# A change to a kernel

A Trainium2 kernel in raw Bass. Each change is traced through the code before it is run; then its result is given, and at the end why.

## The inputs

From the reference program:

~~~python
D_MODEL = 2048
BATCH = 1
SEQ = 512
DEPTH = 2
DEC_BATCH = 8
DEC_SEQ = 1
PAST_LEN = 512
PAGE_SIZE = 128
N_A = DEPTH // 2
N_B = DEPTH - N_A
D_POOL = D_MODEL
POOL_WINDOWS = (2, 4, 8, 16)
N_POOL_GROUPS = len(POOL_WINDOWS)
POOL_GROUP = D_POOL // N_POOL_GROUPS
POOL_BUF = max(POOL_WINDOWS) - 1
HEAD_DIM = 128
N_HEADS = D_MODEL // HEAD_DIM
N_KV = 4
GROUP_REP = N_HEADS // N_KV
D_ATT = N_HEADS * HEAD_DIM
D_KV = N_KV * HEAD_DIM
N_BRANCH = 3
CMP_LEN = 32
CMP_STRIDE = 16
SLC_BLOCK = 64
N_SEL = 8
WINDOW = 512
N_BUCKETS = 32
MAX_DISTANCE = 128
Q_BLOCK = 32
RMS_EPS = 1e-6
SCALE = HEAD_DIM ** -0.5
NEG_INF = -1e30
FORCE_SCORE = 1e9
kernel_name = 'yoco_pool_nsa_decode_step'
~~~

The reference program's inputs, by name, type and shape:

~~~text
x_prompt: float32 [1, 512, 2048]
x_sample: float32 [8, 1, 2048]
state_pool: float32 [1, 8, 15, 2048]
cache_k_cmp: float32 [40, 128, 4, 128]
cache_v_cmp: float32 [40, 128, 4, 128]
cache_k_slc: float32 [40, 128, 4, 128]
cache_v_slc: float32 [40, 128, 4, 128]
state_k_win: float32 [8, 512, 4, 128]
state_v_win: float32 [8, 512, 4, 128]
page_table: int32 [8, 4]
c_prompt: float32 [1, 2048]
c_sample: float32 [8, 2048]
g_norm: float32 [2, 2048]
w_ada: float32 [2, 2048, 6144]
b_ada: float32 [2, 6144]
w_in_a: float32 [1, 2048, 4096]
w_grp: float32 [1, 4, 512, 512]
pool_scale: float32 [1, 2048]
w_out_a: float32 [1, 2048, 2048]
g_kv: float32 [2048]
w_kv: float32 [2048, 3072]
pe_k: float32 [32, 128]
w_ck1: float32 [4096, 128]
w_ck2: float32 [128, 128]
pe_v: float32 [32, 128]
w_cv1: float32 [4096, 128]
w_cv2: float32 [128, 128]
rel_bias: float32 [32, 16]
w_in_b: float32 [1, 2048, 8240]
w_out_b: float32 [1, 2048, 2048]
g_final: float32 [2048]
~~~

## The kernel

This version passes the check below. Parts that the changes do not touch are left out, as marked.

~~~python
from contextlib import ExitStack
import numpy as np
import concourse.bass as bass
from concourse import mybir
F32 = mybir.dt.float32
F32R = mybir.dt.float32r
I32 = mybir.dt.int32
ALU = mybir.AluOpType
ACT = mybir.ActivationFunctionType
AX = mybir.AxisListType
P = 128
DM = 2048
KT = DM // P
TP, TS = 512, 8
T = TP + TS
HT = T // 2
# ... lines 17 to 86 left out
            self.base, self.n = self.start + i * self.per, 0
            body(i)
            assert self.n == self.per
    def ended(self, turns):
        self.base, self.n = self.start + turns * self.per, 0
def looped(eng, own, turns, body, head=1, tail=0):
    for i in range(head):
        own.turn(i, body)
    if turns > head + tail:
        with eng.Fori(head, turns - tail) as i:
            own.turn(i, body)
    for i in range(turns - tail, turns):
        own.turn(i, body)
    own.ended(turns)
Q_U, Q_Z, Q_MIX, Q_OA, Q_KV, Q_G, Q_P, Q_H, Q_OB = 0, 8, 16, 18, 26, 38, 39, 67, 83
D_U, D_Z, D_MIX, D_OA, D_KV, D_G, D_H, D_OB = 0, 8, 16, 24, 32, 44, 45, 61
Q_END = 91
P_0 = 4 * Q_P
N_PAIR, N_PROD = 16, 7
assert P_0 + N_PAIR * N_PROD == 4 * Q_H
# ... lines 107 to 113 stand in the diff
def ada_tile_at(n):
    s, r = divmod(n, SEC)
    if n < N_FIRST:
        return s, r // KT, r % KT, n % RING0, n // RING0 + 1
    return s, r // KT, r % KT, RING0 + (n - N_FIRST) % RING, (n - N_FIRST) // RING + 1
TILES = [0, 5, 5, 5, 5, 6, 5, 5, 6, 5, 5, 6, 6, 0, 0, 0]
def tiles_of_set(n):
    return range(sum(TILES[:n]), sum(TILES[:n + 1]))
def rows_of_set(n):
    return range(2 * n, 2 * n + 2) if n < 10 else range(0)
def bias_of_set(n):
    return {10: range(0, 3), 11: range(3, 6)}.get(n, range(0))
def squares_of_set(n):
# ... lines 127 to 137 stand in the diff
    A = ins
    (y_prompt, y_sample, pool_p, k_cmp_p, v_cmp_p, k_slc_p, v_slc_p, k_win_p, v_win_p,
     pool_s, k_cmp_s, v_cmp_s, k_slc_s, v_slc_s, k_win_s, v_win_s) = outs
    with ExitStack() as ctx:
        def sem(name):
            return ctx.enter_context(nc.semaphore(name))
        def dram(name, shape):
            return nc.dram_tensor(name, shape, F32, kind="Internal").ap()
        BASE = 16512
        cursor = [BASE]
        def place(name, shape, dt=F32):
            n = int(np.prod(shape[1:])) * 4
            t = nc.alloc_sbuf_tensor_at(name, list(shape), dt, offset=cursor[0])
            cursor[0] += (n + 31) // 32 * 32
            return t
        RAW = [place(f"raw{i}", [P, 4, 256]) for i in range(4)]
        HI = [place(f"w_hi{i}", [P, 4, 256], F32R) for i in range(2)]
        LO = [place(f"w_lo{i}", [P, 4, 256], F32R) for i in range(2)]
        CON = place("consts", [P, NCONST])
        MODT = place("modT", [P, 2 * ML, NC])
# ... lines 158 to 168 left out
        X = place("x", [P, KT, T])
# ... lines 170 to 278 left out
        P1C = place("product1_copy", [P, HT])
        P5C = place("product5_copy", [P, HT])
# ... lines 281 to 285 left out
        RB = [place(f"block{i}", [P, 8, P]) for i in range(5)]
# ... lines 287 to 298 left out
        U2 = place("u2", [P, HT])
# ... lines 300 to 364 left out
        S = [bank(f"work{i}") for i in range(3)]
# ... lines 366 to 381 left out
        hi_ready = sem("hi_ready")
        lo_ready = sem("lo_ready")
        w_used = sem("w_used")
# ... lines 385 to 391 left out
        dve_set = sem("dve_set")
# ... lines 393 to 395 left out
        s_cz = sem("pool_zeros")
# ... lines 397 to 410 left out
        h_ready = sem("h_ready")
# ... lines 412 to 439 left out
        cw1 = sem("hidden_done")
# ... lines 441 to 447 left out
        t_sums = sem("t_sums_ready")
        s_sum = sem("s_sums_ready")
# ... lines 450 to 491 left out
        def halves(ap):
            return [ap[:, 0:HT], ap[:, HT:T]]
# ... lines 494 to 505 left out
        def _(sp):
            o = Own(sp, None)
            def load(q, j, src, n=256):
                wait(sp, lo_ready, 4 * q + j - 3)
                sp.dma_start(RAW[j][:, :, 0:n], src).then_inc(raw_full[j], 16)
# ... lines 511 to 570 left out
            for j in range(4):
                sp.wait_ge(lo_ready, 4 * (Q_G - 1) + j + 1)
                w_c1(W1P, 0, s_cwp, j, 4)
            sp.wait_ge(w_used, 4 * Q_G - 1)
            w_c1(W1P, 1, s_cwp, 0, 4)
            w_c1(W1P, 1, s_cwp, 2, 4)
            sp.wait_ge(w_used, 4 * Q_G)
            w_c1(W1P, 1, s_cwp, 1, 4)
            w_c1(W1P, 1, s_cwp, 3, 4)
            for n in range(25, 30):
                sp.wait_ge(tm_ready, n + 1)
                rows = P if n < 29 else TS
                dst = kv_out_p[5][(n - 25) * P:(n - 24) * P] if n < 29 else kv_out_s[5]
                sp.dma_start(dst, TM[n % 4][0:rows, :]).then_inc(tm_last[min(n - 25, 1)], 16)
            sp.wait_ge(cw1, 17)
            for j in range(4):
                load(Q_G, j, cols(w_b, j, 4 * DM, 48), 48)
            def block_load(q, role, k0, c0):
                at = (q % 2) * DM + (q // 2) * 256 + c0
                sp.dma_start(RB[role][:, :, :], w_b.rearrange("(k p) n -> p k n", p=P)[:, k0:k0 + 8, at:at + P]).then_inc(raw_full[role], 16)
# ... lines 591 to 609 stand in the diff
                    pair_store(q - 1, 0)
            def head_tables(i, hh):
                wait(sp, a_done, 6 * i + (hh - 1))
                h = lambda w: w[bass.ds(i, 1)] if not isinstance(i, int) else w[i:i + 1]
                src = h(pair_scr[0])[:, :, TP * hh:TP * hh + TP].rearrange("o p n -> (o p) n")
                sp.dma_start(QS[:, hh, :], src).then_inc(head_in[hh], 16)
                wait(sp, negm, 6 * i + (hh - 1))
                at = 2 * i + hh
                src = (b_scr[bass.ds(at, 1)] if not isinstance(at, int) else b_scr[at:at + 1]).rearrange("o p n -> (o p) n")
                sp.dma_start(BH[:, hh, :], src).then_inc(head_in[hh], 16)
            def heads(i):
                first = isinstance(i, int) and i == 0
                for k in range(8):
                    if first and k == 0:
                        sp.wait_ge(s_sum, 4 * N_PAIR - 1)
                    load(Q_H + 2 * i + k // 4, k % 4, cols(w_b, k % 4, (2 + k // 4) * DM + i * 256))
                    if k == 3 and first:
                        sp.wait_ge(w_used, 4 * Q_H - 2)
                        sp.wait_ge(s_bscr, 16 * (NH // 4))
                        for c in range(2):
                            sp.wait_ge(st_out[c], 16 * (N_PAIR - 1))
                    if k == 2 and not first:
                        head_tables(i, 0)
                    if k == 3:
                        if first:
                            head_tables(i, 0)
                        head_tables(i, 1)
                    if k == 3 and first:
                        pair_store(N_PAIR - 1, 1)
                        pair_store(N_PAIR - 1, 0)
                        for c in range(2):
                            sp.wait_ge(st_out[c], 16 * N_PAIR)
            looped(sp, o, N_TURN, heads)
            page_of = [[sp.value_load(PTAB[0:1, bass.ds(b * NPG + t, 1)], min_val=0, max_val=A["cache_k_slc"].shape[0] - 1)
                        for t in range(NPG)] for b in range(TS)]
            def sample_set(n):
                i, b, kind = n % NSET, n % TS, n // TS
                if n < 5:
                    sp.wait_ge(w_used, 4 * (Q_OB - 1) + (1, 1, 2, 3, 4)[n])
                elif n < NSET:
                    sp.wait_ge(c_done, 48)
                    sp.wait_ge(dve_set, SET_HEADS)
# ... lines 652 to 682 left out
        def _(pool):
# ... lines 684 to 696 left out
            nc.gpsimd.memset(CTF[:, :, :], 0.0).then_inc(s_cz, 1)
            nc.gpsimd.memset(PEZ[:, :, :, :], 0.0).then_inc(s_cz, 1)
# ... lines 699 to 703 left out
            def apply(a):
                l = a
                for k in range(KT):
                    pool.wait_ge(tn_ready, KT * a + k + 1)
                    wait(pool, h_ready, 2 * KT * a + k - 2)
                    tn, hf = TN[k % 2][:, TP:T], (X[:, k, :] if a else HF[k % 3])[:, TP:T]
# ... lines 710 to 733 left out
            for c in range(4):
                pool.wait_ge(w_used, 4 * (Q_U + c + 1) + 2)
                pool.dma_start(x_scr[:, 4 * c * T:4 * (c + 1) * T], flat(X[:, 4 * c:4 * c + 4, :])).then_inc(s_x0, 16)
# ... lines 737 to 743 left out
            for g, w in enumerate(WINDOWS):
                for k in range(4 * g, 4 * g + 4):
# ... lines 746 to 755 left out
                    last = nc.gpsimd.tensor_tensor(u, s_[:, 16:16 + TP], u, ALU.subtract)
# ... lines 757 to 761 left out
            for c in range(4):
                pool.wait_ge(acc_free, 2 * (D_MIX + 2 * c + 2))
                pool.dma_start(flat(X[:, 4 * c:4 * c + 4, :]), x_scr[:, 4 * c * T:4 * (c + 1) * T]).then_inc(s_x1[c], 16)
# ... lines 765 to 768 left out
                               bass.AP(tensor=g_scr.tensor, offset=at, ap=[[0, TS], [2 * GLEN, REP], [1, 513]])).then_inc(s_bds, 16)
            for n in range(NH // 4):
                pool.wait_ge(w_used, 4 * Q_OA + 8 + 4 * n)
                pool.dma_start(b_scr[4 * n:4 * n + 4], bass.AP(tensor=g_scr.tensor, offset=4 * n * 2 * GLEN + P,
                                                               ap=[[2 * GLEN, 4], [-1, P], [1, 512]])).then_inc(s_bscr, 16)
            def kv_rows(i):
                for t in range(5):
                    n = 5 * i + t
                    if n < 2 * TS:
                        c, b = divmod(n, TS)
                        pool.dma_start((k_win_s, v_win_s)[c][b, 0:TP - 1], A[("state_k_win", "state_v_win")[c]][b, 1:TP]).then_inc(s_copy, 16)
                    pool.wait_ge(tm_ready, n + 1)
                    rows = P if t < NT else TS
                    dst = kv_out_p[i][t * P:(t + 1) * P] if t < NT else kv_out_s[i]
                    if i < 2 and t < NT:
                        dst = kv_out_p[i].rearrange("(n l) c -> l n c", l=CS_)[4 * t:4 * t + 4]
                    pool.dma_start(dst, TM[n % 4][0:rows, :]).then_inc(tm_out[n % 4], 16)
            pool.wait_ge(h_ready, 2 * KT)
            pool.dma_start(x_scr, flat(X[:, :, :])).then_inc(s_xs, 16)
            for i in range(5):
                kv_rows(i)
# ... lines 790 to 804 stand in the diff
                for i in range(2):
                    pool.wait_ge(s_co[kv][i], 16 * 4)
            for s in range(4):
                pool.wait_ge(tm_out[s], 16 * len([n for n in range(25) if n % 4 == s]))
            for i in range(2):
                pool.wait_ge(tm_last[i], 16 * (1, 4)[i])
            def gates_out():
                pool.wait_ge(acc_free, 2 * (D_G + 1))
                for br in range(NBR):
                    for g in range(NKV):
                        pool.dma_start(bass.AP(tensor=gd_scr.tensor, offset=br * P + g * 32, ap=[[1, REP], [4, TS]]),
                                       GF[br * NH + g * REP:br * NH + g * REP + REP, TP:T],
                                       allow_slow_non_contiguous=True).then_inc(s_gd, 16)
                pool.wait_ge(s_gd, 16 * 12)
            gates_out()
            pool.wait_ge(s_vcp, 16)
            def group_of(i):
                return i // 2
            def v_load(i):
                g = group_of(i)
# ... lines 825 to 839 left out
            pool.wait_ge(st_out[0], 16 * (N_PAIR - 1))
            pool.wait_ge(st_out[1], 16 * (N_PAIR - 1))
            z_load(0)
            pool.wait_ge(st_added, 5 * (N_PAIR - 1) + 4)
            vc_load(0)
            def heads(i):
                first, last_turn = isinstance(i, int) and i == 0, isinstance(i, int) and i == N_TURN - 1
                for u in range(6):
# ... lines 848 to 864 left out
                    if u == 2 and first:
                        for c in range(2):
                            pool.wait_ge(st_out[c], 16 * N_PAIR)
                        pool.wait_ge(st_added, 5 * N_PAIR)
                        pool.dma_start(KCS[:, :, :], kcs_scr.rearrange("b p n -> p b n")).then_inc(s_cin[0], 16)
                    if u == 3 and not last_turn:
# ... lines 871 to 876 left out
            nc.gpsimd.memset(PX[:, :], 0.0).then_inc(s_cz, 1)
# ... lines 878 to 882 left out
            for n in range(2 * TS):
# ... lines 884 to 887 left out
                if n == 2:
                    pool.wait_ge(dve_set, SET_HEADS)
# ... lines 890 to 900 left out
            pool.dma_start(flat(X[:, :, :]), x_scr).then_inc(s_xb, 16)
# ... lines 902 to 905 left out
        def _(act):
            o = Own(act, None)
            def hi(q, j, fewer=0):
                act.wait_ge(raw_full[j], 16 * (q + (1 - fewer)))
                wait(act, w_used, 4 * q + j - 1)
                n = P if isinstance(q, int) and q == Q_G else 256
                nc.scalar.activation(HI[j % 2][:, :, 0:n], RAW[j][:, :, 0:n], ACT.Copy).then_inc(hi_ready, 1)
# ... lines 913 to 916 left out
            def square(r, k, slot):
# ... lines 918 to 921 left out
                nc.scalar.activation(to[:, :], dyn(X, k).rearrange("p o t -> p (o t)"), ACT.Square).then_inc(sq_ready, 1)
# ... lines 923 to 925 left out
            def rms(r):
                act.wait_ge(stat_done, r + 1)
                bank, to = (S, RMS) if r else (D, RSTD)
                for half in range(2):
                    last = nc.scalar.activation(to[:, half * HT:(half + 1) * HT], bank[half][:, 0:HT], ACT.Sqrt,
                                                scale=1.0 / DM, bias=CON[:, C_EPS:C_EPS + 1])
                last.then_inc(rms_ready, 1)
            def hidden(n, kv, out, bank=2):
                act.wait_ge(cw1, n + 1)
                wait(act, cw2, n - 1)
                nc.scalar.activation(out[kv][:, :], (S[2] if bank == 2 else D[3])[:, 0:NKV * NCMP], ACT.Silu, bias=PEC[:, kv:kv + 1]).then_inc(csr, 1)
            def pages_out(n, slot, used=None):
                if used is None:
                    wait(act, cw1, n - 1)
# ... lines 940 to 967 left out
            def apply(a):
                l = a
                for k in range(KT + 1):
                    if k < KT:
                        act.wait_ge(tn_ready, KT * a + k + 1)
                        wait(act, h_ready, 2 * KT * a + k - 2)
                        nc.scalar.activation((X[:, k, :] if a else HF[k % 3])[:, 0:TP], TN[k % 2][:, 0:TP], ACT.Identity,
                                             scale=AMOD[:, l, k, 0:1], bias=MODT[:, ML * l + k, 0:1]).then_inc(hf_ready, 1)
                    if k and a < 2:
                        act.wait_ge(hf_ready, KT * a + k)
                        act.wait_ge(hfs_ready, KT * a + k)
                        if a == 1:
                            act.wait_ge(w_used, 4 * (Q_G - 1) + (k - 1) // 4 + 1)
                        nc.scalar.activation(HH[:, k - 1, :], X[:, k - 1, :] if a else HF[(k - 1) % 3][:, :], ACT.Copy).then_inc(hhi_ready, 1)
# ... lines 982 to 987 left out
                    if a == 1 and k == 2:
                        hi(Q_G - 1, 3)
# ... lines 990 to 996 left out
            def evac(dst, mm):
                for half, h in enumerate(halves(dst)):
                    last = nc.scalar.activation(h, D[2 * mm + half][:, 0:HT], ACT.Copy)
# ... lines 1000 to 1015 left out
            def z_pairs(i):
# ... lines 1017 to 1023 left out
                for mm in range(2):
                    dense_tile(Q_Z + i, D_Z + i, mm)
                    for half, h in enumerate(halves(dyn(ZS, 2 * i + mm).rearrange("p o t -> p (o t)"))):
                        last = nc.scalar.activation(h, D[2 * mm + half][:, 0:HT], ACT.Silu)
# ... lines 1028 to 1057 left out
            def kv_hi(k):
                act.wait_ge(w_used, 4 * (Q_OA + 7) + k // 4 + 1)
                act.wait_ge(acc_free, 2 * D_OA + k + 1)
                nc.scalar.activation(HH[:, k, :], X[:, k, :], ACT.Copy, scale=vec(2, k)).then_inc(hhi_ready, 1)
# ... lines 1062 to 1070 left out
            for k in range(8, 12):
                kv_hi(k)
            hi(Q_KV, 1)
            for k in range(12, 14):
                kv_hi(k)
            squares(1, 7)
            for k in range(14, 16):
                kv_hi(k)
            hi(Q_KV, 2)
            rms(1)
            hi(Q_KV, 3)
            hi(Q_KV + 1, 0)
            def kv_pair(i):
                for qq, j in ahead(Q_KV + i):
                    if not (i == 11 and j in (0, 3)):
                        hi(qq, j)
            for i in range(1, 12):
                kv_pair(i)
            act.wait_ge(amod, 2)
            act.wait_ge(s_xs, 16)
# ... lines 1091 to 1097 stand in the diff
                    for s in range(4):
                        act.wait_ge(tm_out[s], 16 * len([m for m in range(25) if m % 4 == s]))
                    for s in range(2):
                        act.wait_ge(tm_last[s], 16 * (1, 4)[s])
                else:
                    act.wait_ge(t_sums, (1, 3, 4, 2)[n])
                k0, at = ((0, 0), (8, HT), (8, 0), (0, HT))[n]
                nc.scalar.activation(TH[:, k0:k0 + 8, at:at + HT], X[:, k0:k0 + 8, at:at + HT], ACT.Copy).then_inc(hhi_ready, 1)
            def block_hi(p):
                q, s = divmod(p, N_PROD)
                if s in (S_P1, S_P4, S_P2):
                    act.wait_ge(raw_full[PROD_ROLE[s]], 16 * (Q_P + q + 1))
                else:
                    act.wait_ge(s_sum, 4 * q + {S_P5: 1, S_P6: 2, S_P7: 3, S_P3: 4}[s])
                act.wait_ge(w_used, P_0 + max(p - 2, 0 if p else -4))
                nc.scalar.activation(HB[slot_of(p)][:, :, :], RB[PROD_ROLE[s]][:, :, :], ACT.Copy).then_inc(hi_ready, 1)
            def shaped(q):
                return dict(func=ACT.Silu) if q % 2 else dict(func=ACT.Copy, scale=SCALE)
            def pair_out(q, c):
                act.wait_ge(st_added, 5 * q + (5, 4)[c])
                at = (HT, 0)[c]
# ... lines 1119 to 1122 left out
            hi(Q_G, 0)
            hi(Q_G, 1)
            hi(Q_G, 2)
            t_hi(0)
            hi(Q_G, 3)
# ... lines 1128 to 1130 left out
            act.wait_ge(w_used, 4 * (Q_G + 1))
            for half in range(2):
                last = nc.scalar.activation(GF[:, half * HT:(half + 1) * HT], D[2 + half][0:48, 0:HT], ACT.Sigmoid)
# ... lines 1134 to 1136 left out
            for p in range(N_PROD * N_PAIR):
                q, s = divmod(p, N_PROD)
                if s in (S_P1, S_P5):
                    act.wait_ge(w_used, P_0 + p + 1)
                    wait(act, st_added, 5 * (q - 1) + 4)
                    nc.scalar.activation((P1C, P5C)[s][:, :], D[s][:, 0:HT], ACT.Copy).then_inc(st_copied, 1)
                    if s == S_P1 and q:
                        pair_out(q - 1, 0)
                elif s == S_P2:
                    if q == N_PAIR - 1:
                        hi(Q_H, 0, FEWER)
                    act.wait_ge(w_used, P_0 + p + 1)
# ... lines 1149 to 1151 left out
                    nc.scalar.activation(STG[0][:, 0:HT], D[0][:, 0:HT], **shaped(q)).then_inc(st_copied, 1)
                    pair_out(q, 1)
                if p + 3 < N_PROD * N_PAIR:
# ... lines 1155 to 1157 left out
            pair_out(N_PAIR - 1, 0)
# ... lines 1159 to 1179 left out
                        last = nc.scalar.activation(PTH[:, at:at + w], S[b][:, 0:w], ACT.Copy)
                        last.then_inc(pt_ready, 1)
            def z_out(i, b, mm):
                dense_tile(Q_H + 2 * i + b, D_H + 2 * i + b, mm)
                wait(act, y_add, 4 * i)
                for half in range(2):
                    nc.scalar.activation(ZB[:, b + 1, mm, half * HT:(half + 1) * HT], D[2 * mm + half][:, 0:HT], ACT.Silu)
                to = dyn(SZD[:, b + 1], 2 * i + mm).rearrange("p o b -> p (o b)")
                nc.scalar.activation(to, D[2 * mm + 1][:, TP - HT:HT], ACT.Silu).then_inc(acc_free, 1)
            def heads(i):
                first, last_turn = isinstance(i, int) and i == 0, isinstance(i, int) and i == N_TURN - 1
                def quarters(ks):
                    for k in ks:
                        hi(Q_H + 2 * i + k // 4, k % 4, FEWER)
                for u in range(6):
                    if u == 1:
                        act.wait_ge(vcg_in, 16 * (i + 1))
                        nc.scalar.activation(VCGH[:, :], VCG[:, :], ACT.Copy).then_inc(vh_ready, 1)
                    if u == 3:
                        act.wait_ge(vg_in, 32 * (i + 1))
# ... lines 1200 to 1206 stand in the diff
                            z_out(i, 0, 0)
# ... lines 1208 to 1217 stand in the diff
                    turned(i, 7)
                    z_out(i, 1, 0)
                    z_out(i, 1, 1)
            looped(act, o, N_TURN, heads, 1, 1)
            nc.scalar.activation(STAT[:, 14:15], CON[:, 0:1], ACT.Exp)
            def exp_sample(n):
                act.wait_ge(sd_step, n + 1)
                src = (SC[:, :], SD[1][:, :], SD[0][:, :])[n]
                nc.scalar.activation(src, src, ACT.Exp, bias=SST[:, n:n + 1], accum_out=SST[:, 4 + n:5 + n]).then_inc(sd_exp, 1)
            def rows_out(n):
                wait(act, dsc, n - 1)
                for g in (1, 3):
                    act.wait_ge(ctr, 64 + 4 * n + g + 1)
                    nc.scalar.activation(RT_T[n % 2][:, g, :], S[(4 * n + g) % 3][:, :], ACT.Copy).then_inc(ctre[1], 1)
            for n in range(2 * TS):
                rows_out(n)
                if n == 8:
                    exp_sample(0)
                if n == 12:
                    exp_sample(1)
# ... lines 1238 to 1259 left out
        def _(dve):
            o = Own(dve, own["dve"])
            V = nc.vector
            def lo(q, j):
                dve.wait_ge(hi_ready, 4 * q + j + 1)
                n = P if isinstance(q, int) and q == Q_G else 256
                V.tensor_tensor(LO[j % 2][:, :, 0:n], RAW[j][:, :, 0:n], HI[j % 2][:, :, 0:n].bitcast(F32), ALU.subtract).then_inc(lo_ready, 1)
            V.memset(RELA[32:33, :], NEG).then_inc(dve_set, 1)
            def x_turned(g):
# ... lines 1269 to 1271 left out
                V.tensor_copy(X[:, 4 * k4:4 * k4 + 4, t * P:t * P + n],
# ... lines 1273 to 1316 left out
            def pages_out(n, slot, used=None):
                if used is None:
                    wait(dve, cw1, n - 1)
# ... lines 1320 to 1334 left out
            dve.wait_ge(s_cz, 2)
# ... lines 1336 to 1359 left out
            def apply(a):
                for k in range(KT + 2):
                    if k < KT:
# ... lines 1363 to 1365 left out
                        V.tensor_tensor(TN[k % 2][:, :], X[:, k, :], RSTD[:, :], ALU.mult).then_inc(tn_ready, 1)
                    if k >= 2:
                        dve.wait_ge(hhi_ready, 2 * KT * a + k - 1)
                        V.tensor_tensor(HL[:, k - 2, :], X[:, k - 2, :] if a else HF[(k - 2) % 3][:, :], HH[:, k - 2, :].bitcast(F32),
                                        ALU.subtract).then_inc(h_ready, 1)
                    if a == 0 and k == 3:
                        compress_out(13)
                    if a == 0 and k == 7:
                        dve.wait_ge(cw1, 16)
# ... lines 1375 to 1380 left out
                    if a == 1 and k == 2:
                        lo(Q_G - 1, 3)
# ... lines 1383 to 1386 left out
                    if a == 1 and k == 11:
                        dve.wait_ge(h_ready, 2 * KT + 8)
                        V.tensor_tensor(X[:, 0:8, 0:HT], X[:, 0:8, HT:T], X[:, 0:8, 0:HT], ALU.subtract).then_inc(t_sums, 1)
# ... lines 1390 to 1392 left out
            def los(q0, n):
                def body(i):
                    for q, j in ahead(q0 + i):
                        if not (q0 == Q_G - 2 and i == 1 and j == 0):
# ... lines 1397 to 1412 left out
            for g, w in enumerate(WINDOWS):
# ... lines 1414 to 1416 left out
                last = V.scalar_tensor_tensor(out=us, in0=STMP[:, :, :], scalar=1.0 / w, in1=us, op0=ALU.mult, op1=ALU.subtract)
# ... lines 1418 to 1421 left out
            def pooled_lo(g):
                dve.wait_ge(s_ph, g + 1)
                V.tensor_tensor(PLO[g % 2][:, :, :], Y[:, 4 * g:4 * g + 4, :], PHI[g % 2][:, :, :].bitcast(F32), ALU.subtract).then_inc(s_pl, 1)
            def y_lo(n, k):
                dve.wait_ge(ys_hi, KT * n + k + 1)
                V.tensor_tensor(HL[:, k, :], Y[:, k, :], HH[:, k, :].bitcast(F32), ALU.subtract).then_inc(ys, 1)
# ... lines 1428 to 1430 left out
            for n in range(8):
# ... lines 1432 to 1436 left out
                for mm in range(2):
# ... lines 1438 to 1442 left out
                    for half, h in enumerate(halves(Y[:, m, :])):
                        last = V.scalar_tensor_tensor(out=h, in0=D[2 * mm + half][:, 0:HT], scalar=vec(4, m),
# ... lines 1445 to 1451 left out
            def resid(l, q0, d0):
                def body(i, last=None):
# ... lines 1454 to 1464 left out
                    for mm in range(2):
# ... lines 1466 to 1470 left out
                        x = dyn(X, m).rearrange("p o t -> p (o t)")
                        gate = dyn(MODT, m + ML * l + 2 * KT).rearrange("p o n -> p (o n)")
                        a, b = D[2 * mm], D[2 * mm + 1]
                        V.scalar_tensor_tensor(out=x[:, 0:HT], in0=a[:, 0:HT], scalar=gate[:, 0:1], in1=x[:, 0:HT], op0=ALU.mult, op1=ALU.add)
                        V.scalar_tensor_tensor(out=x[:, HT:TP], in0=b[:, 0:TP - HT], scalar=gate[:, 0:1], in1=x[:, HT:TP], op0=ALU.mult, op1=ALU.add)
                        dve.wait_ge(acc_free, 2 * (d0 + i) + mm - 1)
                        o(V.tensor_tensor(RT[mm][:, :], b[:, TP - HT:HT], gate[:, 1:NC], ALU.mult))
# ... lines 1478 to 1482 left out
            def kv_lo(k):
                dve.wait_ge(hhi_ready, KT + k + 1)
                V.scalar_tensor_tensor(out=HL[:, k, :], in0=X[:, k, :], scalar=vec(2, k), in1=HH[:, k, :].bitcast(F32),
                                       op0=ALU.mult, op1=ALU.subtract).then_inc(h_ready, 1)
# ... lines 1487 to 1498 left out
            def kv_out(i, pp, dst):
                q, d = Q_KV + 2 * i + pp, D_KV + 2 * i + pp
                for mm in range(2):
# ... lines 1502 to 1505 left out
                    for half in range(2):
                        at = slice(half * HT, (half + 1) * HT)
                        row = dst[:, 2 * pp + mm, :]
                        if i >= 2:
                            last = V.tensor_tensor(row[:, at], D[2 * mm + half][:, 0:HT], RSTD[:, at], ALU.mult)
                            continue
                        for a, b in (((0, 256), (256, 260)), ((260, 272), (272, TP), (TP, T)))[half]:
                            got, rs = D[2 * mm + half][:, a - half * HT:b - half * HT], RSTD[:, a:b]
# ... lines 1514 to 1522 left out
                    last.then_inc(acc_free, 1)
            def token_rows(n):
                rows = P if n % 5 < NT else TS
                dve.wait_ge(kv_tr, n + 1)
                if n == 29:
                    dve.wait_ge(tm_last[0], 16)
                elif n >= 4:
                    dve.wait_ge(tm_out[n % 4], 16 * (n // 4))
                V.tensor_copy(TM[n % 4][0:rows, :], S[n % 2][0:rows, :]).then_inc(tm_ready, 1)
            for i, src in enumerate((KCF, VCF, KS, VF, KW, VF)):
                if i == 5:
                    dve.wait_ge(kv_tr, 20)
                for pp in range(2):
                    q = Q_KV + 2 * i + pp
                    for qq, j in ahead(q):
                        if not (q == Q_KV and j == 1 or q == Q_G - 1 and j in (0, 3)):
                            lo(qq, j)
                        if q == Q_KV and j == 2:
                            rstd(1)
                        if i and (pp == 0 or j == 1):
                            token_rows(5 * (i - 1) + (4 if pp else (j - 1) % 4))
# ... lines 1544 to 1553 stand in the diff
            compress_out(17)
            def block_lo(p):
                q, s = divmod(p, N_PROD)
                dve.wait_ge(hi_ready, P_0 + p + 1)
                V.tensor_tensor(LB[slot_of(p)][:, :, :], RB[PROD_ROLE[s]][:, :, :], HB[slot_of(p)][:, :, :].bitcast(F32),
                                ALU.subtract).then_inc(lo_ready, 1)
            def t_lo(n):
                dve.wait_ge(hhi_ready, 3 * KT + n + 1)
                if n < 2:
                    dve.wait_ge(t_sums, 3 + n)
                k0, at = ((0, 0), (8, HT), (8, 0), (0, HT))[n]
                V.tensor_tensor(TL[:, k0:k0 + 8, at:at + HT], X[:, k0:k0 + 8, at:at + HT], TH[:, k0:k0 + 8, at:at + HT].bitcast(F32),
                                ALU.subtract).then_inc(h_ready, 1)
            def sum_s1(q):
                for role in (R_A21, R_A22):
                    dve.wait_ge(raw_full[role], 16 * (Q_P + q + 1))
                if q == 0:
                    dve.wait_ge(w_used, 4 * Q_G + 3)
                wait(dve, s_sum, 4 * q)
                V.tensor_tensor(RB[R_S][:, :, :], RB[R_A21][:, :, :], RB[R_A22][:, :, :], ALU.add).then_inc(s_sum, 1)
            def sum_s2(q):
                dve.wait_ge(raw_full[R_A11], 16 * (Q_P + q + 1))
# ... lines 1576 to 1582 stand in the diff
                V.tensor_tensor(RB[R_A12][:, :, :], RB[R_A12][:, :, :], RB[R_S][:, :, :], ALU.subtract).then_inc(s_sum, 1)
            def block_out(q, s):
                dve.wait_ge(w_used, P_0 + N_PROD * q + s + 1)
                if s == S_P6:
                    dve.wait_ge(st_copied, 3 * q + 1)
                    V.tensor_tensor(U2[:, :], D[3][:, 0:HT], P1C[:, :], ALU.add).then_inc(st_added, 1)
                elif s == S_P7:
                    dve.wait_ge(st_copied, 3 * q + 2)
                    V.tensor_tensor(P1C[:, :], D[3][:, 0:HT], P1C[:, :], ALU.add).then_inc(st_added, 1)
                    if q == 0:
                        dve.wait_ge(s_gd, 16 * 12)
                        dve.wait_ge(g_tr, 1)
                    wait(dve, st_out[1], 16 * q)
                    dve.wait_ge(st_added, 5 * q + 2)
                    V.scalar_tensor_tensor(out=STG[1][:, 0:HT], in0=D[2][:, 0:HT], scalar=-1.0, in1=P1C[:, :],
                                           op0=ALU.mult, op1=ALU.add).then_inc(st_added, 1)
                    V.tensor_tensor(STG[1][:, HT:T], P5C[:, :], P1C[:, :], ALU.add).then_inc(st_added, 1)
# ... lines 1600 to 1612 stand in the diff
                q, s = divmod(p, N_PROD)
                if s in (S_P6, S_P7, S_P3):
                    block_out(q, s)
                if p + 3 < N_PROD * N_PAIR:
                    block_lo(p + 3)
                    ahead_q, r = divmod(p + 3, N_PROD)
                    if r == S_P5:
                        sum_s2(ahead_q)
                        sum_s3(ahead_q)
                    elif r == S_P2:
                        sum_s4(ahead_q)
                    elif r == S_P3 and ahead_q + 1 < N_PAIR:
                        sum_s1(ahead_q + 1)
                elif p == N_PROD * N_PAIR - 2:
                    lo(Q_H, 0)
                if p == 0:
                    t_lo(2)
                    sum_s3(0)
                    t_lo(3)
                elif p == 1:
                    dve.wait_ge(g_tr, 1)
                    V.tensor_copy(flat(GT[:, :, :]), S[0][:, 0:NT * 48]).then_inc(dve_set, 1)
            dve.wait_ge(dve_set, SET_GATES)
            W_AT = [0, 1, 3, 6]
            def softmax(i, u):
# ... lines 1638 to 1642 left out
                if u < 2:
# ... lines 1644 to 1649 left out
                    o(V.tensor_reduce(STAT[:, 0:4], pr, AX.X, ALU.max))
                    V.tensor_tensor(pr, pr, STAT[:, 0:4].unsqueeze(2).broadcast_to([P, NT, NCMP]), ALU.subtract).then_inc(negm, 1)
# ... lines 1652 to 1661 left out
            def factor(i, u):
                n, br, hh = 6 * i + u, u // 2, u % 2
                dve.wait_ge(e_done, n + 1)
                if u < 2:
                    o(V.tensor_reduce(STAT[:, 4:8], PR[u % 2][:, 0:NT * NCMP].rearrange("p (t n) -> p t n", n=NCMP), AX.X, ALU.add))
# ... lines 1667 to 1675 left out
            def turned(i, u):
# ... lines 1677 to 1679 left out
                if um < 2:
                    dve.wait_ge(pt_ready, before + 1)
                    V.tensor_tensor(PTL[0:NCMP, 0:512], S[0][0:NCMP, :], PTH[0:NCMP, 0:512].bitcast(F32), ALU.subtract).then_inc(pt2_ready, 1)
                    return
                for b, at, w in ((0, 0, 512), (1, 512, 384), (2, 896, 256)):
                    dve.wait_ge(pt_ready, before + b + 1)
                    last = V.tensor_tensor(PTL[:, at:at + w], S[b][:, 0:w], PTH[:, at:at + w].bitcast(F32), ALU.subtract)
# ... lines 1687 to 1696 left out
                    dve.wait_ge(zb_in, 16 * (i + 1))
                    V.tensor_tensor(y, O[:, :], z, ALU.mult).then_inc(o_used, 1)
                    return
                dve.wait_ge(acc_free, 2 * (D_H + 2 * i + (br - 1 - 2 * back)) + hh + 1)
                V.tensor_tensor(z, O[:, :], z, ALU.mult).then_inc(o_used, 1)
                dve.wait_ge(o_used, m + 1)
                if br == 2:
                    dve.wait_ge(y_add, 4 * i + (hh + 1 - 4 * back))
                V.tensor_tensor(y, y, z, ALU.add).then_inc(y_add, 1)
            def heads(i):
                first, last_turn = isinstance(i, int) and i == 0, isinstance(i, int) and i == N_TURN - 1
                def quarters(ks):
                    for k in ks:
                        lo(Q_H + 2 * i + k // 4, k % 4)
                for u in range(6):
                    if u == 1:
                        dve.wait_ge(vh_ready, 2 * i + 1)
                        V.tensor_tensor(VCGL[:, :], VCG[:, :], VCGH[:, :].bitcast(F32), ALU.subtract)
                    if u == 3:
                        dve.wait_ge(vh_ready, 2 * i + 2)
# ... lines 1717 to 1729 stand in the diff
                    turned(i, 6)
                    quarters((7,))
                    turned(i, 7)
                    weighed(i, 6)
                    weighed(i, 7)
# ... lines 1735 to 1741 stand in the diff
                    dve.wait_ge(ctr, 64 + 4 * n + g + 1)
                    V.tensor_copy(RT_T[n % 2][:, g, :], S[(4 * n + g) % 3][:, :]).then_inc(ctre[0], 1)
            def compressed(part):
                if part == 0:
                    dve.wait_ge(dsc, TS)
                    o(V.tensor_tensor(SC[:, :], D[3][:, 0:NCMP], BD[:, CL - 1:CL + CS_ * (NCMP - 1):CS_], ALU.add))
                    o(V.tensor_reduce(SST[:, 0:1], SC[:, :], AX.X, ALU.max))
                    V.tensor_scalar(SST[:, 0:1], SST[:, 0:1], -1.0, None, ALU.mult).then_inc(sd_step, 1)
                elif part == 1:
                    dve.wait_ge(sd_exp, 1)
                    o(V.reciprocal(SST[:, 8:9], SST[:, 4:5]))
                    o(V.tensor_scalar(SC[:, :], SC[:, :], SST[:, 8:9], None, ALU.mult))
                    for g in range(NKV):
                        last = V.tensor_copy(PX[32 * g:32 * g + 32, NCMP * g:NCMP * g + NCMP], SC[32 * g:32 * g + 32, :])
                    last.then_inc(sd_ev, 1)
                elif part == 2:
                    dve.wait_ge(sd_pe, 1)
                    V.tensor_copy(PTC[:, :], D[3][0:NKV * NCMP, P:2 * P]).then_inc(sd_ev, 1)
                    V.tensor_scalar(PX[:, :], PX[:, :], GD[:, 0:1], None, ALU.mult).then_inc(sd_ev, 1)
                elif part == 3:
# ... lines 1762 to 1764 left out
                elif part == 4:
# ... lines 1766 to 1768 left out
                    o(V.tensor_reduce(SST[:, 12:13], DRP[:, 0, :], AX.X, ALU.min))
                    o(V.tensor_scalar(DRP[:, 1, :], DRP[:, 0, :], SST[:, 12:13], None, ALU.is_equal))
                    o(V.tensor_tensor(DRP[:, 1, :], DRP[:, 1, :], CON[:, C_IOTA:C_IOTA + 7], ALU.mult))
                    o(V.tensor_reduce(SST[:, 13:14], DRP[:, 1, :], AX.X, ALU.max))
# ... lines 1773 to 1785 left out
            def greatest(br):
                o(V.tensor_reduce(SST[:, 2 - br:3 - br], SD[br][:, :], AX.X, ALU.max))
# ... lines 1788 to 1877 left out
        def _(pe):
# ... lines 1879 to 1913 left out
            def bias_rows(n):
                pe.wait_ge(s_rel, 32)
                pe.wait_ge(dve_set, SET_NEG)
# ... lines 1917 to 1920 left out
            def stat(r):
# ... lines 1922 to 1928 left out
                for half in range(2):
                    last = mm_(((S if r else D)[half])[:, 0:HT], ones, (SUM if r else SUM0)[:, half * HT:(half + 1) * HT], start=True, stop=True)
# ... lines 1931 to 1937 left out
            def hidden(n, kv, src, w1, by_residue=True, bank=2, between=None):
# ... lines 1939 to 1948 left out
                last.then_inc(cw1, 1)
# ... lines 1950 to 2018 left out
            def products(out, slot, kk, mm, hi_src, lo_src, k, first, end, n=P):
                cols_ = slice(mm * P, mm * P + n)
                for part, src in ((HI, hi_src), (HI, lo_src), (LO, hi_src)):
                    for half in range(2):
                        last = mm_(out[half][0:n, 0:HT], part[slot][:, kk, cols_], src[:, k, half * HT:(half + 1) * HT],
                                   start=(first and part is HI and src is hi_src), stop=(end and part is LO))
                return last
            def quad(q, d, j, ready=None, between=None):
                pe.wait_ge(lo_ready, 4 * q + j + 1)
# ... lines 2028 to 2055 left out
            pairs_mods(Q_U, D_U, N_FIRST, (h_ready, 0), {4: 2})
# ... lines 2057 to 2072 left out
            for n in range(8):
# ... lines 2074 to 2076 left out
                pe.wait_ge(lo_ready, 4 * Q_MIX + n + 1)
# ... lines 2078 to 2100 left out
            for q in range(12):
                for j in range(4):
                    n = 5 * (q // 2 - 1) + 4 * (q % 2) + j
                    beside = q >= 2 and (q % 2 == 0 or j == 0)
                    quad(Q_KV + q, D_KV + q, j, (h_ready, KT) if q == 0 else None, (lambda: kv_turn(n)) if beside else None)
# ... lines 2106 to 2115 left out
            for j in range(4):
                pe.wait_ge(lo_ready, 4 * Q_G + j + 1)
                pe.wait_ge(h_ready, 2 * KT + 4 * (j + 1))
# ... lines 2119 to 2129 left out
            def block_product(q, s):
                p = N_PROD * q + s
                pe.wait_ge(lo_ready, P_0 + p + 1)
                if q == 0 and s in (S_P5, S_P6, S_P4, S_P7):
                    pe.wait_ge(h_ready, 3 * KT + s)
# ... lines 2135 to 2140 left out
                elif s == S_P4:
                    wait(pe, st_added, 5 * (q - 1) + 3)
                elif s == S_P7:
# ... lines 2144 to 2149 left out
                k0, at = ((0, 0), (0, 0), (8, HT), (8, 0), (0, HT), (8, 0), (8, HT))[s]
                b_hi, b_lo = (HH, HL) if s in (S_P1, S_P2, S_P3) else (TH, TL)
                begin = s in (S_P1, S_P5, S_P6, S_P4)
                for kk in range(8):
                    for part, w, b in ((0, HB, b_hi), (1, HB, b_lo), (2, LB, b_hi)):
                        last = mm_(out[:, 0:HT], w[slot_of(p)][:, kk, :], b[:, k0 + kk, at:at + HT],
                                   start=(begin and kk == 0 and part == 0), stop=(kk == 7 and part == 2), skip_group_check=True)
                last.then_inc(w_used, 1)
            for q in range(N_PAIR):
                for s in range(N_PROD):
# ... lines 2160 to 2162 left out
            pe.wait_ge(dve_set, SET_GATES)
            pe.wait_ge(st_copied, 3 * N_PAIR)
            pe.wait_ge(st_added, 5 * N_PAIR)
            def half_quad(q, d, j, mm):
                if mm == 0:
                    pe.wait_ge(lo_ready, 4 * q + j + 1)
# ... lines 2169 to 2306 left out
            for n in range(2 * TS):
                if n + 1 < 2 * TS:
                    turn_set(n + 1)
                if n == TS:
                    pe.wait_ge(dve_set, SET_HEADS)
# ... lines 2312 to 2336 left out
            def y_turn(n):
# ... lines 2338 to 2342 left out
                for k in range(4):
                    last = tr(to[0:rows, P * k:P * k + P], X[:, 4 * k4 + k, t * P:t * P + rows], ident)
# ... lines 2345 to 2369 left out
~~~

## The check

Each version is built for the chip and then run in the instruction-level simulator with its race detector on. The run must end, and the outputs must be finite and agree with the reference within bounds. A version can fail by a data race, a semaphore race, a deadlock, NaN or inf, wrong values, a read of memory that it has not written, or a refusal by the build. The simulator fills memory that was never written with NaN and refuses most reads of bytes that still belong to an earlier tile.

## Change 1, to the kernel above

~~~diff
--- before.py
+++ after.py
@@ -107,7 +107,7 @@
 FEWER = Q_H - Q_P - N_PAIR
 S_P1, S_P5, S_P6, S_P4, S_P7, S_P2, S_P3 = range(N_PROD)
 R_A11, R_A21, R_A22, R_A12, R_S = range(5)
-PROD_ROLE = (R_A11, R_S, R_S, R_A22, R_A21, R_A12, R_A12)
+PROD_ROLE = (R_A11, R_S, R_S, R_A22, R_A11, R_A12, R_A12)
 N_SEC, SEC = 6, 32
 N_FIRST = 2 * SEC
 RING0, RING = 8, 4
@@ -127,11 +127,14 @@
     return {10: range(0, 3), 11: range(3, 6), 12: range(6, 8)}.get(n, range(0))
 def slot_of(p):
     return (p + 2) % 3
-MID = {0: (1,), 3: (5,)}
-LATE = {0: (2,), 1: (3,), 2: (4,), 3: (6,), 4: (7,), 5: (8,)}
+HI_FIRST = {0: (1,), 2: (4,), 3: (5,), 5: (8,)}
+HI_LAST = {0: (2,), 1: (3,), 3: (6,), 4: (7,)}
+LO_FIRST = {0: (1,), 2: (3,), 3: (5,), 5: (7,)}
+LO_NEXT = {2: (4,), 5: (8,)}
+LO_LAST = {0: (2,), 3: (6,)}
 FIRST_HALF = (0, 3, 5, 8, 11, 13, 16)
 N_TURN = 8
-SET_NEG, SET_PAD, SET_GATES, SET_HEADS = 1, 2, 3, 4
+SET_NEG, SET_GATES, SET_HEADS = 1, 2, 3
 def ahead(q):
     return [(q, 1), (q, 2), (q, 3), (q + 1, 0)]
 def build(nc, ins, outs):
@@ -591,19 +594,25 @@
             def pair_store(q, c):
                 sp.wait_ge(st_post, 2 * q + 2 - c)
                 sp.dma_start(pair_scr[q % 2][q // 2][:, TP * c:TP * c + TP], STG[c][:, 0:TP]).then_inc(st_out[c], 16)
+            sp.wait_ge(lo_ready, 4 * Q_G + 1)
+            block_load(0, R_A11, 0, 0)
             for q in range(N_PAIR):
-                sp.wait_ge(lo_ready, 4 * Q_G + 1)
+                if q == 0:
+                    sp.wait_ge(lo_ready, 4 * Q_G + 2)
                 wait(sp, s_sum, 4 * (q - 1) + 3)
-                block_load(q, R_A11, 0, 0)
+                block_load(q, R_A21, 0, P)
                 if q == 0:
                     sp.wait_ge(lo_ready, 4 * Q_G + 3)
-                sp.wait_ge(lo_ready, P_0 + N_PROD * (q - 1) + S_P4 + 1)
+                else:
+                    sp.wait_ge(lo_ready, P_0 + N_PROD * (q - 1) + S_P4 + 1)
                 block_load(q, R_A22, 8, P)
-                sp.wait_ge(lo_ready, P_0 + N_PROD * (q - 1) + S_P7 + 1)
-                block_load(q, R_A21, 0, P)
+                if q:
+                    sp.wait_ge(lo_ready, P_0 + N_PROD * (q - 1) + S_P7 + 1)
+                    block_load(q, R_A11, 0, 0)
                 if q == 0:
                     sp.wait_ge(lo_ready, 4 * Q_G + 4)
-                sp.wait_ge(lo_ready, P_0 + N_PROD * (q - 1) + S_P3 + 1)
+                else:
+                    sp.wait_ge(lo_ready, P_0 + N_PROD * (q - 1) + S_P3 + 1)
                 block_load(q, R_A12, 8, 0)
                 if 0 < q:
                     pair_store(q - 1, 1)
@@ -790,15 +799,10 @@
             pool.wait_ge(amod, 2)
             pool.wait_ge(s_xs, 16)
             apply(1)
-            pool.wait_ge(t_sums, 1)
-            pool.wait_ge(h_ready, 3 * KT)
-            b21, b22 = X[:, 8:KT, 0:HT], X[:, 8:KT, HT:T]
-            t1, t3 = X[:, 0:8, 0:HT], X[:, 0:8, HT:T]
-            nc.gpsimd.tensor_tensor(t3, b22, t3, ALU.subtract).then_inc(t_sums, 1)
-            pool.wait_ge(t_sums, 2)
-            nc.gpsimd.tensor_tensor(b22, b22, t1, ALU.subtract).then_inc(t_sums, 1)
-            pool.wait_ge(t_sums, 3)
-            nc.gpsimd.tensor_tensor(b21, b22, b21, ALU.subtract).then_inc(t_sums, 1)
+            pool.wait_ge(cw1, 17)
+            for j in range(4):
+                last = nc.gpsimd.memset(RAW[j][:, :, 48:P], 0.0)
+            last.then_inc(s_cz, 1)
             pool.wait_ge(cout, 18)
             pool.dma_start(vc_scr, VCP[:, :, :].rearrange("p g d -> p (g d)")).then_inc(s_vcp, 16)
             for kv in range(2):
@@ -1091,7 +1095,7 @@
             apply(1)
             hidden(16, 0, CSILP)
             hidden(17, 1, CSILP, 3)
-            act.wait_ge(dve_set, SET_PAD)
+            act.wait_ge(s_cz, 3)
             def t_hi(n):
                 if n == 0:
                     act.wait_ge(t_sums, 1)
@@ -1200,7 +1204,7 @@
                         nc.scalar.activation(VGH[:, :, :, :], VG[:, :, 0:NT - 1, :], ACT.Copy).then_inc(vh_ready, 1)
                     if not first or u >= 2:
                         turned(i, u)
-                    quarters((u + 1,) if last_turn else MID.get(u, ()))
+                    quarters((u + 1,) if last_turn else HI_FIRST.get(u, ()))
                     exps(i, u)
                     if last_turn:
                         if u == 3:
@@ -1208,10 +1212,9 @@
                             z_out(i, 0, 1)
                     elif u in (2, 5):
                         z_out(i, u // 3, 0)
-                        quarters(LATE[u])
                         z_out(i, u // 3, 1)
                     else:
-                        quarters(LATE[u])
+                        quarters(HI_LAST[u])
                 if last_turn:
                     turned(i, 6)
                     quarters((7,))
@@ -1544,10 +1547,6 @@
                     if q < Q_G - 1:
                         kv_out(i, pp, src)
             apply(1)
-            dve.wait_ge(cw1, 17)
-            for j in range(4):
-                last = V.memset(RAW[j][:, :, 48:P], 0.0)
-            last.then_inc(dve_set, 1)
             compress_out(16)
             lo(Q_G, 0)
             lo(Q_G, 1)
@@ -1576,7 +1575,7 @@
                 dve.wait_ge(lo_ready, P_0 + N_PROD * q + S_P5 + 1)
                 V.tensor_tensor(RB[R_S][:, :, :], RB[R_S][:, :, :], RB[R_A11][:, :, :], ALU.subtract).then_inc(s_sum, 1)
             def sum_s3(q):
-                V.tensor_tensor(RB[R_A21][:, :, :], RB[R_A11][:, :, :], RB[R_A21][:, :, :], ALU.subtract).then_inc(s_sum, 1)
+                V.tensor_tensor(RB[R_A11][:, :, :], RB[R_A11][:, :, :], RB[R_A21][:, :, :], ALU.subtract).then_inc(s_sum, 1)
             def sum_s4(q):
                 dve.wait_ge(s_sum, 4 * q + 3)
                 dve.wait_ge(lo_ready, P_0 + N_PROD * q + S_P2 + 1)
@@ -1600,13 +1599,21 @@
                 else:
                     wait(dve, st_out[0], 16 * q)
                     V.tensor_tensor(STG[0][:, HT:T], D[1][:, 0:HT], U2[:, :], ALU.add).then_inc(st_added, 1)
+            dve.wait_ge(h_ready, 3 * KT)
+            b21, b22 = X[:, 8:KT, 0:HT], X[:, 8:KT, HT:T]
+            t1, t3 = X[:, 0:8, 0:HT], X[:, 0:8, HT:T]
+            V.tensor_tensor(t3, b22, t3, ALU.subtract).then_inc(t_sums, 1)
             lo(Q_G, 2)
+            dve.wait_ge(t_sums, 2)
+            V.tensor_tensor(b22, b22, t1, ALU.subtract).then_inc(t_sums, 1)
             lo(Q_G, 3)
             t_lo(0)
             block_lo(0)
             sum_s1(0)
             block_lo(1)
             sum_s2(0)
+            dve.wait_ge(t_sums, 3)
+            V.tensor_tensor(b21, b22, b21, ALU.subtract).then_inc(t_sums, 1)
             t_lo(1)
             block_lo(2)
             for p in range(N_PROD * N_PAIR):
@@ -1717,13 +1724,15 @@
                         V.tensor_tensor(VGL[:, :, 0:NT - 1, :], VG[:, :, 0:NT - 1, :], VGH[:, :, :, :].bitcast(F32), ALU.subtract)
                     if not first or u >= 2:
                         turned(i, u)
-                    quarters((u + 1,) if last_turn else MID.get(u, ()))
+                    quarters((u + 1,) if last_turn else LO_FIRST.get(u, ()))
                     softmax(i, u)
+                    if not last_turn:
+                        quarters(LO_NEXT.get(u, ()))
                     if not first or u >= 2:
                         weighed(i, u)
                     factor(i, u)
                     if not last_turn:
-                        quarters(LATE[u])
+                        quarters(LO_LAST.get(u, ()))
                 if first:
                     dve.wait_ge(st_out[0], 16 * N_PAIR)
                 if last_turn:
@@ -1735,7 +1744,7 @@
             looped(dve, o, N_TURN, heads, 1, 1)
             V.memset(STAT[:, 15:16], 0.0).then_inc(dve_set, 1)
             dve.wait_ge(s_bd, 16 * 2)
-            dve.wait_ge(s_cz, 3)
+            dve.wait_ge(s_cz, 4)
             def rows_out(n):
                 wait(dve, dsc, n - 1)
                 for g in (0, 2):
~~~

### Trace

1. Hunks in order.
- `PROD_ROLE`: P7 takes its block from `R_A11`, no longer from `R_A21`.
- `MID`/`LATE` become separate HI and LO tables; `SET_PAD` goes and `dve_set` is renumbered.
- SP: the order and waits of `block_load` change, over `RB[0..3]`, `lo_ready`, `s_sum`.
- Pool: three X subtractions leave; the four pad memsets of `RAW[j][:, :, 48:P]` arrive with `s_cz`.
- ACT: the pad wait becomes `s_cz` 3; the `quarters` calls move.
- DVE: the pad memsets leave; `sum_s3` writes `RB[R_A11]`; three X subtractions arrive; `quarters` calls move; the late wait becomes `s_cz` 4.

2. Semaphore constants. `dve_set` is incremented by the RELA memset (1), the GT copy (2) and the STAT memset (3), matching `SET_NEG, SET_GATES, SET_HEADS = 1, 2, 3`. `s_cz` gets CTF (1), PEZ (2), the pads (3) and PX (4). All increments come from Pool in that order, so 3 means pads and 4 means PX. Closed.

3. Pad memsets on Pool. Could they hit RAW while the compression weights are in use? Pool waits `cw1` 17, the same value SP uses before `load(Q_G, j, ..., 48)`. SP writes columns 0:48 and Pool 48:128, which are disjoint. ACT reads columns 0:128 after `raw_full` and `s_cz` 3, and DVE's `lo` follows `hi_ready`. The operands are SBUF F32, reachable by Pool. Closed.

4. X subtractions on DVE. The first, t3, comes after `h_ready` 3*KT, so the HL subtractions, and the HH copies they waited for, are complete. t3 takes `t_sums` from 1 to 2. `dve.wait_ge(t_sums, 2)` precedes b22, giving 3. `t_sums` 3 precedes b21, giving 4. ACT's `t_hi` waits (1, 3, 4, 2) name the finished regions: t1, b22, b21, t3. `t_lo(0)` waits 3, already issued. `t_lo(1)` waits 4, issued just before it. Is there a cycle with ACT? `lo(Q_G, 3)` needs `hi(Q_G, 3)`, which follows `t_hi(0)`, needing only 1. The places of the later `t_hi` calls are left out. No cycle follows from the printed lines.

5. `sum_s3` arithmetic. The old form put A11 - A21 in A21; the new one puts the same value in A11, where P7 reads it. P1's HI read of A11 is complete before `block_lo(P1)`, because that call waits on `hi_ready`. `sum_s2` has already waited for the A11 load, and `sum_s1` for A21. `sum_s2` reads A11 directly ahead of the `sum_s3` write. This is a same-queue read followed by a write; the Trainium skill's VectorE page describes the next op not starting until the pipe empties, and its stale-data warning concerns read-after-write. P7's hi waits `s_sum` 4q+3. Values hold.

6. Steady block loads, q=1. A21 waits `s_sum` 3, after S3(0), its last reader. A22 waits `lo_ready` through P4(0). A11 waits `P_0 + S_P7 + 1`, after both P7 reads. A12 waits through P3(0). For q=0, A11, A21, A22 and A12 wait for the `Q_G` lo counts 1, 2, 3 and 4. These are one count per RAW buffer 0 to 3, so RB[0..3] evidently lie over RAW[0..3]. The shared `raw_full[role]` and equal 4096-byte sizes agree. The placement lines 281 to 285 are left out. `raw_full[0]` reaches 16*(Q_P+q+1), one load per pair. Closed for q = 0 to 15 inside the loop.

7. The exit from the pair loop. What releases A11 of q=15 to the head-weight loads? SP runs `heads(0)`, k=0:
`sp.wait_ge(s_sum, 4 * N_PAIR - 1)` and then `load(Q_H, 0, ...)`, whose wait is `wait(sp, lo_ready, 4 * q + j - 3)`.
The numbers are `s_sum` >= 63, which is S3 of q=15, and `lo_ready` >= 4*Q_H - 3 = P_0 + 112 - 3 = P_0 + 109.
Products of q=15 are P1=105, P5=106, P6=107, P4=108, P7=109, P2=110, P3=111. A count of P_0+109 says that products through 108 are done, so only through P4. P7 would need P_0+110.

8. Old code at that point: A11's last access was the read in S3, which 63 covered. P7's block lay in A21 = RAW[1], and `load(Q_H, 1)` waits P_0+110, exactly P7's lo. The new code has S3 in A11 = RAW[0], still to be read twice after S3 completes:
`nc.scalar.activation(HB[slot_of(p)]..., RB[PROD_ROLE[s]]...)` and the `LB` subtraction, both for p=109.

9. Does another SP wait cover p=109? The last ones are the q=15 A12 load, waiting for P3 of q=14, then `pair_store(14, 1)` and `pair_store(14, 0)`. The latter needs `st_post` 30, from `pair_out(14, 0)`, reached in ACT's iteration p=105. ACT's P7 hi is issued in iteration 106 and DVE's P7 lo in iteration 106, after `block_out` of p=106 if any. None of SP's waits depends on those two. P4's lo is issued on DVE at p=105, so `lo_ready` P_0+109 can be met while P7's hi and lo are still ahead. The `s_sum` 63 wait is met still earlier, at p=103.

10. The result is a DMA write of RAW[0] with `w_b` columns, with nothing ordering it after ACT's and DVE's reads of the same 4096 bytes per partition. The DMA's first-byte latency may let the values survive, but supplies no order. The ACT hi for `Q_H`, 0 checks only `raw_full[0]`; it does not hold the DMA back.

11. The other slots at the exit. RAW[1] (A21) waits P_0+110 and its last read was S3. RAW[2] (A22) waits P_0+111, after P4. RAW[3] (A12) waits P_0+112, after P3. Only RAW[0] is open.

12. Quarters. HI order over a turn is 1,2 | 3 | 4 | 5,6 | 7 | 8; LO is 1,2 | none | 3,4 | 5,6 | none | 7,8. Both keep the ascending order that the counts need. Could ACT's hi(4) at u=2 stall? It needs `w_used` through k=2, whose lo is at u=0. hi(8) at u=5 needs k=6, whose lo is at u=3. Whether PE runs quad k=3 ahead of the transposes that DVE's `turned(i, 2)` needs stands in left-out lines 2169 to 2306, so no hang is shown.

13. Weighing. The pads, `dve_set`, X sums and steady block loads close. The RAW[0] reload for `Q_H` lacks any edge from P7's two reads of the last pair, and this missing edge is present on every schedule. A hang through the moved quarters remains possible but unsupported. The forecast is a data race on RAW[0]/RB[R_A11], met at the first head load.

Verdict before the run: it fails with a data race (chance of passing: 7 in 100).

### Result

The version failed with a data race.

~~~text
RaceCondition: Single-core race (core 0)
READ(block0_170) without proper synchronization with prior op WRITE(raw0_49) that updates raw_full0 to 896, but this READ only waited on raw_full0 >= 880. The prior op is SDMA packets on HWDGE queue of SP (qSPDynamicHW) engines 0,1,2,3,4,5,6,7,8,9,10,11,12,13,14,15 (#522 on engine 0).
Prior Instruction I-1999 :  SP DMACopy wait:S[lo_ready]>=265 out=[dt.float32@raw0_49_set:[[1024, 128], [256, 4], [1, 256]]] in=[dt.float32@in_w_in_b_set+4096:[[8240, 128], [1054720, 4], [1, 256]]] queue=qSPDynamicHW mode=Copy oob_is_err=True cce_op=AluOpType.bypass single_packet=False ant_dge_precooked=True  update:S[raw_full0]+=16
Current Instruction I-5228 : ACT Activation wait:S[w_used]>=263 out=[dt.float32r@block_hi0_175_set:[[1024, 128], [1, 1024]]] in=[dt.float32@block0_170_set:[[1024, 128], [1, 1024]], 0, 1, 0] func=ActivationFunctionType.Copy  update:S[hi_ready]++1
~~~

## Trying a fix

Steps 7 to 10 found this: the `lo_ready` >= 265 load is `load(Q_H, 0)`; the `w_used` >= 263 reader is `block_hi(109)`, P7 of q=15. SP must count P7's LB subtraction, `lo_ready` 266, since its `hi_ready` wait orders ACT's read too.

~~~diff
--- before.py
+++ after.py
@@ -631,5 +631,5 @@
                 for k in range(8):
                     if first and k == 0:
-                        sp.wait_ge(s_sum, 4 * N_PAIR - 1)
+                        sp.wait_ge(lo_ready, P_0 + N_PROD * (N_PAIR - 1) + S_P7 + 1)
                     load(Q_H + 2 * i + k // 4, k % 4, cols(w_b, k % 4, (2 + k // 4) * DM + i * 256))
                     if k == 3 and first:
~~~

The wait is 156 + 105 + 4 + 1 = 266. P7's LB subtraction follows S3 and ACT's P7 copy, so the replaced `s_sum` 63 is covered. Neither P7 operation needs a head-weight load, so no cycle shows. The other three slots already wait 266, 267 and 268. What remains is a fault the race hid, chiefly a stall from the moved quarters against PE lines left out. Chance of passing: 87 in 100.

The patched version passed the check.

The run confirms that one count on `lo_ready` removes the reported race and that nothing else fails in the simulator; the patched version was not run on a chip. The patch cures the fault. It gives up only an overlap: the first head load can no longer start before P7's `LB` subtraction, and shares 266 with j = 1. The moved quarters and X subtractions passed together, so neither is proven alone. That ACT issues `block_hi(109)` in iteration 106, ahead of its head copies, rests on lines 1155 to 1157, which are left out; the run that ended bears out only that no cycle arises.

## Why change 1 failed

A reload must be ordered after the buffer's last reader where, as here, that is an instruction of ACT or DVE, and `PROD_ROLE` with `sum_s3` made that reader P7 instead of S3 for `R_A11`. Before the change, `s_sum` 63 covered S3, and the count of j = 1 covered P7 in `R_A21`. By the code of change 1 no semaphore orders the first head load after P7's two reads of `R_A11`, so a chip could multiply with head weights in place of A11−A21. A chip was not run.

The trace in hindsight. The forecast was right. Steps 7 to 9 decided it, and they hold: the count stops at P4 while P7's two reads are still ahead. One detail of step 10 is false: `hi` for `Q_H`, 0 does not check only `raw_full[0]`, since it also waits `w_used` 4·67+0−1 = 267. Its conclusion stands, because neither wait holds the DMA back. In step 5, `sum_s2` stands directly ahead of `sum_s3` only from q = 1; for q = 0 other DVE instructions lie between. The page that step 5 cites also lets a next op that is not held start earlier, so the emptied pipe is not what orders that read and write. Step 6 inferred from `raw_full` and equal sizes that the blocks lie over RAW; the message confirms it for `raw0` and `block0`. The message names only the ACT read; by the same count the DVE read in `block_lo` was exposed too. Steps 4 and 12 left open the `t_hi` placement and the moved quarters, on left-out lines. The patched version keeps both, and they raise no failure in the simulator.

To carry over. When a change gives a shared buffer a later last reader, recount every wait that frees it, including the first reload by the next phase after the loop, where a generic count may stop one product short.
